# A change to a kernel

A Trainium2 kernel in Tile. Each change is traced through the code before it is run; then its result is given, and at the end why.

## The inputs

From the reference program:

~~~python
D_MODEL = 2048
BATCH = 1
SEQ = 128
DEPTH = 1
DEC_BATCH = 1
DEC_SEQ = 512
PAST_LEN = 128
GRID_W = 64
NORM_EPS = 1e-6
N_MOD = 6
GDN_HEADS = 8
GDN_DK = 128
GDN_DV = 128
GDN_CONV = 3
GDN_CHUNK = 64
MLA_HEADS = 8
MLA_Q_LORA = 512
MLA_KV_LORA = 512
MLA_NOPE = 128
MLA_ROPE = 64
MLA_DV = 128
MLA_QK = MLA_NOPE + MLA_ROPE
ROPE_THETA = 10000.0
Q_BLOCK = 128
D_FF = 5632
FFN_CONV = 3
GDN_QKV_W = GDN_HEADS * (2 * GDN_DK + GDN_DV)
GDN_OUT_W = GDN_HEADS * GDN_DV
MLA_OUT_W = MLA_HEADS * MLA_DV
MIX_W = GDN_OUT_W + MLA_OUT_W
IN_SPLITS = (GDN_QKV_W, GDN_OUT_W, 2 * GDN_HEADS, 2 * GDN_HEADS, MLA_Q_LORA, MLA_KV_LORA, MLA_ROPE)
IN_COLS = GDN_QKV_W + GDN_OUT_W + 4 * GDN_HEADS + MLA_Q_LORA + MLA_KV_LORA + MLA_ROPE
kernel_name = 'hybrid_gdn_mla_prefix_dit_step'
~~~

The reference program's inputs, by name, type and shape:

~~~text
x_prompt: float32 [1, 128, 2048]
x_sample: float32 [1, 512, 2048]
state_gdn: float32 [1, 1, 2, 8, 128, 128]
cache_mla_ckv: float32 [1, 1, 128, 512]
cache_mla_kpe: float32 [1, 1, 128, 64]
c: float32 [1, 2048]
c_ctx: float32 [2048]
w_ada: float32 [1, 2048, 12288]
b_ada: float32 [1, 12288]
norm1_g: float32 [1, 2048]
w_in: float32 [1, 2048, 5216]
gdn_conv_w: float32 [1, 3, 3072]
gdn_a_log: float32 [1, 2, 8]
gdn_dt_bias: float32 [1, 2, 8]
gdn_norm_g: float32 [1, 128]
mla_q_norm_g: float32 [1, 512]
mla_w_q_b: float32 [1, 512, 1536]
mla_kv_norm_g: float32 [1, 512]
mla_w_kv_b: float32 [1, 512, 2048]
w_out: float32 [1, 2048, 2048]
norm2_g: float32 [1, 2048]
w_up: float32 [1, 2048, 11264]
ffn_conv_w: float32 [1, 3, 11264]
ffn_conv_b: float32 [1, 11264]
w_down: float32 [1, 5632, 2048]
final_norm_g: float32 [2048]
~~~

## The kernel

This version passes the check below. Parts that the changes do not touch are left out, as marked.

~~~python
from contextlib import ExitStack
import concourse.bass as bass
import concourse.tile as tile
from concourse import bass_utils, mybir
from concourse._compat import with_exitstack
F32 = mybir.dt.float32
F32R = mybir.dt.float32r
AF = mybir.ActivationFunctionType
ALU = mybir.AluOpType
AX = mybir.AxisListType
PSUM = bass.MemoryType.PSUM
DRAM = bass.MemoryType.DRAM
P = 128
# ... lines 14 to 19 left out
NF = 44
C0 = 192
CH = 320
PW = 641
# ... lines 24 to 58 left out
def step_kernel(ctx: ExitStack, tc: tile.TileContext, a, dbg=None, stop=None):
# ... lines 60 to 86 left out
    g_d = dram.tile([NF, P, T], F32, name="g_d")
# ... lines 88 to 99 left out
    raws_, parts = {}, {}
# ... lines 101 to 107 left out
    def split_chunk(raw, n, pl, bufs, on_pool=False):
# ... lines 109 to 111 left out
        (pool if on_pool else dve).tensor_tensor(lo[:, :, 0:n], raw[:, :, 0:n], hi.bitcast(F32)[:, :, 0:n], ALU.subtract)
        return hi, lo
    def w_split(i):
        if i < len(plan) and i not in parts:
            w_load(i)
            parts[i] = split_chunk(*raws_[i], wp, 2, i in pooled)
    def w_next():
# ... lines 119 to 125 left out
        return parts.pop(i)
    bg = []
    def spawn(gen):
        bg.append([gen, 0])
    fill = {"step": 3.0, "due": 0.0, "gen": None}
    def fill_tick(n=1.0):
        if fill["gen"]:
            fill["due"] += n / fill["step"]
            while fill["due"] >= 1.0:
                fill["due"] -= 1.0
                next(fill["gen"], None)
    def tick():
        fill_tick()
        for e in list(bg):
# ... lines 140 to 142 left out
            try:
                e[1] = (next(e[0]) or 1) - 1
# ... lines 145 to 174 left out
    def tok_chunks(ps, ext=0):
        return [(ps[:, C0:TL], slice(0, CH)), (ps[:, TL:C0 + T + ext], slice(CH, T + ext))]
    def dense(movs, sink, ntile=2, before=None, alloc=None, ext=0):
        ps = [(alloc or ps_pair)(i) for i in range(ntile)]
# ... lines 179 to 193 left out
        act.activation(out, ps, AF.Ln, scale=inv, bias=epst)
        act.activation(out, out, AF.Exp, scale=-0.5)
    def col_sums(acc):
        ps = ps_pair(0)
# ... lines 198 to 208 left out
        ps = bank("ada_ps")
# ... lines 210 to 229 left out
    def modulated(x, rb, hi, lo, kt, scale, v):
# ... lines 231 to 234 left out
        (pool if kt % 2 else dve).tensor_tensor(lo[:, kt, 0:T], v, hi.bitcast(F32)[:, kt, 0:T], ALU.subtract)
    def gemv_fill(pl, jobs):
# ... lines 237 to 243 left out
        def finish(g, acc):
            ps = fill["ps"]()
# ... lines 246 to 297 left out
    fill["ps"] = lambda: bank("ada_ps")
    with tc.tile_pool(name="xp", bufs=1, side="right") as xp:
        cond = xp.tile([P, KT, 4], F32R, name="cond")
        dve.tensor_copy(cond[:, :, 0:2], csil)
        dve.tensor_tensor(cond[:, :, 2:4], csil, cond.bitcast(F32)[:, :, 0:2], ALU.subtract)
# ... lines 303 to 315 left out
        def part(j):
# ... lines 317 to 326 left out
        ps = [ps_pair(0), ps_pair(1), ps3.tile([P, 1024], F32, name="mm2")]
        for kg in range(4):
            for j in range(LA) if kg == 0 else ():
                part(j)
            for j in (2 * kg, 2 * kg + 1):
                part(j + LA)
# ... lines 333 to 344 left out
        fill["step"] = SH
        fill["gen"] = gemv_fill([xp, 2, 1], ada_jobs(2 * NSP, 16))
# ... lines 347 to 361 left out
        for _ in fill["gen"]:
            pass
        dve.tensor_copy(h_hi[:, :, T:T + 2], mod[:, 0:KT, :])
        dve.tensor_tensor(h_lo[:, :, T:T + 2], mod[:, 0:KT, :], h_hi.bitcast(F32)[:, :, T:T + 2], ALU.subtract)
# ... lines 366 to 372 left out
    fill["step"] = 3.5
    fpl = [fst.enter_context(tc.tile_pool(name="fpool", bufs=1, side="right")), 2, 1]
    fill["gen"] = gemv_fill(fpl,
                            [z_job(0, 4, a["w_z0"]), z_job(4, EZ, a["w_z1"])] + ada_jobs(32, 80))
    gz = hst.enter_context(tc.tile_pool(name="gz", bufs=1))
    gp = gst.enter_context(tc.tile_pool(name="gp", bufs=1, side="right"))
# ... lines 379 to 394 left out
    def biased(func, lat, ctx_, ps, rows=slice(0, P)):
# ... lines 396 to 413 left out
    def gates(ps):
# ... lines 415 to 435 left out
        dve.scalar_tensor_tensor(g, u, -1.0, e, ALU.add, ALU.subtract)
# ... lines 437 to 447 left out
        dve.tensor_tensor(gl_, g, gh.bitcast(F32), ALU.subtract)
# ... lines 449 to 457 left out
        dve.tensor_tensor(edec, pcv[:, 2], gc, ALU.subtract)
        act.activation(edec, edec, AF.Exp)
        act.activation(egl, pcv[:, 2], AF.Exp)
    def gdn(h, st):
# ... lines 462 to 618 left out
        def scaled(bs, pv, upd):
            vs = gp.tile([P, 2, P], F32, name="vs") if upd else None
            for d in range(2):
                if upd:
                    dve.tensor_scalar(vs[:, d, :], pv[:, d * P:(d + 1) * P], cc[:, 2, d, bs[d]:bs[d] + 1], None,
# ... lines 624 to 626 left out
            return vs
        def s_upd(bs, vs):
            pn = bank("s_ps")
            for d in range(2):
                pe.matmul(pn[:, d * P:(d + 1) * P], ktok[:, bs[d], :], vs[:, d, :], start=True, stop=True)
# ... lines 632 to 648 left out
        vs = scaled((4, 4), pvc, True)
        for s in range(4):
# ... lines 651 to 658 left out
            if s == 0:
                pn = s_upd((4, 4), vs)
# ... lines 661 to 671 left out
            vs = scaled(bs, pv, s < 3)
# ... lines 673 to 678 left out
            if s < 3:
                pn = s_upd(bs, vs)
# ... lines 681 to 717 left out
    def gdn_q(h, st):
# ... lines 719 to 724 left out
        pq = bank("q_ps")
        for b in range(5):
            pe.matmul(pq[:, b:b + 1], q2[:, blk(b)], ones[:, 0:1], start=True, stop=True)
        dve.tensor_scalar(st["sm"][:, 4, :], pq[:, 0:5], EPS, 128.0 * EPS, ALU.add, ALU.mult)
# ... lines 729 to 787 left out
    while not heads[H - 1].get("normed"):
# ... lines 789 to 804 left out
    def split(dst_hi, dst_lo, src):
        act.copy(dst_hi, src)
        dve.tensor_tensor(dst_lo, src, dst_hi.bitcast(F32), ALU.subtract)
# ... lines 808 to 837 left out
    fill["ps"] = lambda: bank2("ada_ps")
    fill["step"] = 1.0
# ... lines 840 to 856 left out
    def key_rope():
# ... lines 858 to 864 left out
        dve.tensor_tensor(krs[64:128, :], kr, krs.bitcast(F32)[0:64, :], ALU.subtract)
# ... lines 866 to 869 left out
    def p_rope(w, quad, i):
        ps = proj_ps()
# ... lines 872 to 878 left out
        for e in range(2):
# ... lines 880 to 884 left out
            dve.tensor_tensor(ql, rr[s, :], st_.bitcast(F32)[s, :], ALU.subtract)
            hd[4 * quad + 2 * i + e]["r"] = (st_, ql)
    def p_q(w, h, i):
        ps = proj_ps()
# ... lines 889 to 895 left out
        ps = proj_ps()
# ... lines 897 to 904 left out
        ps = proj_ps()
# ... lines 906 to 1015 left out
    for n, (h, x) in enumerate(steps):
# ... lines 1017 to 1023 left out
        if npiece:
            next(pieces, None)
# ... lines 1026 to 1028 left out
        fill_tick(ft)
        t_part(n, 2)
        if npiece:
            next(pieces, None)
        fill_tick(ft)
        a_part(n)
    mst.close()
    if stop == "mla":
        sp.dma_start(dbg("d_mix", (16, P, T)), mix_d)
        return
    nst = ctx.enter_context(ExitStack())
    nrm = nst.enter_context(tc.tile_pool(name="nrm", bufs=1))
    acc = nrm.tile([P, T], F32, name="acc2")
    def residual(x, ps, t, gate):
        for cc, sl in ((0, slice(0, TL)), (1, slice(TL, T))):
            dve.scalar_tensor_tensor(x[:, sl], ps[:, C0 + sl.start:C0 + sl.stop],
                                     mod[:, gate + t, cc:cc + 1], x[:, sl], ALU.mult, ALU.add)
    def sumsq(acc, sq, x, t):
        if t == 0:
            act.activation(acc, x, AF.Square)
        else:
            act.activation(sq, x, AF.Square)
            dve.tensor_tensor(acc, acc, sq, ALU.add)
    with tc.tile_pool(name="op", bufs=1) as op:
        m_hi = op.tile([P, KT, T], F32R, name="m_hi")
        m_lo = op.tile([P, KT, T], F32R, name="m_lo")
        ms, xt = {}, {}
        def m_load(k):
            if k < KT:
                ms[k] = op.tile([P, T], F32, tag="m", name="m", bufs=4)
                sp.dma_start(ms[k], mix_d[k])
        def x_load(t):
            if t < KT:
                xt[t] = op.tile([P, T], F32, tag="xt", name="xt", bufs=6)
                sp.dma_start(xt[t], a["x"][:, t, :])
        def m_split(kg):
            for k in range(4 * kg, 4 * kg + 4):
                if k == 0:
                    for k2 in range(4):
                        m_load(k2)
                split(m_hi[:, k, :], m_lo[:, k, :], ms.pop(k))
                m_load(k + 4)
            x_load(kg)
        fill["step"] = FW
        fpl[:] = [op, FB, 2]
        nps = [0]
        def three(i):
            nps[0] += 1
            return psa.tile([P, 1024], F32, tag="pj", name="pj", bufs=1) if nps[0] % 3 == 0 else ps_pair(nps[0] % 3 - 1)
        for p in range(8):
            def o_sink(i, ps):
                t = 2 * p + i
                x = xt.pop(t)
                residual(x, ps, t, 32)
                sp.dma_start(x2_d[t], x)
                sumsq(acc, op.tile([P, T], F32, tag="sq", name="sq3", bufs=2), x, t)
                x_load(t + 4)
            dense(lambda kt: (m_hi[:, kt, :], m_lo[:, kt, :]), o_sink, before=m_split if p == 0 else None, alloc=three)
        for _ in fill["gen"]:
            pass
    fill["gen"] = None
    sums = col_sums(acc)
    nst.close()
    fst.close()
    pst.close()
    psf = ctx.enter_context(tc.tile_pool(name="psf", bufs=2, space=PSUM))
    ust = ctx.enter_context(ExitStack())
    bp = ctx.enter_context(tc.tile_pool(name="bp", bufs=1))
    bt = [[bp.tile([P, 7, CH], F32R, name=f"b_{q}{j}") for q in ("hi", "lo")] for j in range(8)]
    P1, P2, P3, P4, P5, P6, P7 = 0, 1, 2, 3, 4, 5, 6
    def bset(i, j):
        return bt[j][0][:, i, :], bt[j][1][:, i, :]
    def sub(out, x, y):
        pool.tensor_tensor(out, x, y, ALU.subtract)
    wy = ctx.enter_context(tc.tile_pool(name="wy", bufs=1, side="right"))
    raw, us, vs = {}, {}, {}
    def u_load(t, pl=None):
        if t < 2 * NF:
            r1 = wp.tile([P, 4, 256], F32, tag="wraw", name="wraw")
            r2 = pl or wx.tile([P, 4, 256], F32, tag="wraw2", name="wraw2", bufs=2)
# ... lines 1109 to 1128 stand in the diff
        if p == NF:
            return None
        t = 2 * p + g // 3
        src = vs.pop(p) if g == 6 else (raw[t][1], raw[t][0], us.get(t))[g % 3]
# ... lines 1133 to 1142 stand in the diff
        rstd_bcast(rb, sums, 1.0 / D)
        xt = {}
        def x2_load(n):
            if n < KT:
                kt = (0, 8, 4, 12)[n // 4] + n % 4
                xt[kt] = hp2.tile([P, T], F32, tag="xt", name="x2t", bufs=XB)
                sp.dma_start(xt[kt], x2_d[kt])
        def modulated2(kt):
            x = xt[kt]
            (pool if kt % 2 else dve).tensor_tensor(x, x, rb, ALU.mult)
            for cc, sl in ((0, slice(0, TL)), (1, slice(TL, T))):
                act.activation(x[:, sl], x[:, sl], AF.Identity, scale=mod[:, 64 + kt, cc:cc + 1],
                               bias=mod[:, 48 + kt, cc:cc + 1])
            return x
        def b_sums(j):
            b1, b2 = xt.pop(j), xt.pop(8 + j)
            b11, b12, b21, b22 = b1[:, 0:CH], b1[:, CH:T], b2[:, 0:CH], b2[:, CH:T]
            t1 = hp2.tile([P, CH], F32, name="t1", bufs=2)
            sub(t1, b12, b11)
            t2 = hp2.tile([P, CH], F32, name="t2", bufs=2)
            sub(t2, b22, t1)
            sub(b12, b22, b12)
            sub(b21, t2, b21)
            for n, src in ((P5, t1), (P6, t2), (P7, b12), (P4, b21)):
                split(*bset(n, j), src)
        ps = [ps_pair(i) if i < 2 else psf.tile([P, 1024], F32, tag="dn", name="dn") for i in range(4)]
        for n in range(XB - 4):
            x2_load(n)
        for c in range(4):
            j0 = 4 * (c // 2)
            first, second = (P1, P7) if c % 2 == 0 else (P2, P3)
            for j in range(j0, j0 + 4):
                x = modulated2(j + 8 * (c % 2))
                split(*bset(first, j), x[:, 0:CH])
                split(*bset(second, j), x[:, CH:T])
                if c == 0:
                    x2_load(XB - 4 + j)
            for p in range(2):
                hi, lo = w_next()
                for k in range(4):
                    mh, ml = zip(bset(first, j0 + k), bset(second, j0 + k))
                    for q, (wt, m) in enumerate(((hi, mh), (hi, ml), (lo, mh))):
                        for i in range(2):
                            for (o, _), x in zip(tok_chunks(ps[2 * p + i]), m):
                                pe.matmul(o, wt[:, k, i * P:(i + 1) * P], x, start=c + k + q == 0,
                                          stop=c == 3 and k == 3 and q == 2)
            if c % 2:
                for j in range(j0, j0 + 4):
                    if j == JA:
                        u_load(4, wp.tile([P, 4, 256], F32, tag="wraw", name="wraw"))
                        w = u_prep(2, 0)
                        u_sums(4)
                    if j == JB:
                        w_g1 = u_prep(2, 1)
                    b_sums(j)
                    x2_load(XB + 2 * j)
                    x2_load(XB + 1 + 2 * j)
    cp = ctx.enter_context(tc.tile_pool(name="cp", bufs=1, side="right"))
    wst = ctx.enter_context(ExitStack())
    wx = wst.enter_context(tc.tile_pool(name="wx", bufs=1, side="right"))
    raws = []
    for name in ("rawa", "rawg"):
        r = cp.tile([P, 643], F32, name=name)
        for z in (0, 513, 642):
            pool.memset(r[:, z:z + 1], 0.0)
        raws.append(r)
    def fconv(i, j):
        dst = cp.tile([P, PW], F32, name="ca" if i == 0 else "cg")
        act.activation(dst, raws[i][:, 1:642], AF.Identity, scale=v1(V_FW + 88 + j), bias=v1(V_FB + j))
        dve.scalar_tensor_tensor(dst, raws[i][:, 0:641], v1(V_FW + j), dst, ALU.mult, ALU.add)
        dve.scalar_tensor_tensor(dst, raws[i][:, 2:643], v1(V_FW + 176 + j), dst, ALU.mult, ALU.add)
        return dst
    aa = {}
    def g_out(p):
        c, g = aa.pop(p)
        dve.tensor_tensor(g, g, c, ALU.mult)
        sp.dma_start(g_d[p, :, 0:TL], g[:, 0:TL])
        sp.dma_start(g_d[p, :, TL:T], g[:, TL + 1:T + 1])
    def plain_post(p):
        for i in range(2):
            act.copy(raws[i][:, 1:513], ps[2 * p + i][:, C0:C0 + TL])
            act.copy(raws[i][:, 514:642], ps[2 * p + i][:, C0 + TL:C0 + T])
        c, g = fconv(0, p), fconv(1, NF + p)
# ... lines 1226 to 1228 left out
    pq, tt = {}, {}
    def u_mm(p, g, w):
        if g < 3:
            pq[p, g] = ps_pair(g) if g < 2 else psf.tile([P, 1024], F32, tag="dn", name="dn")
        if g == 6:
            pq[p, 6] = psf.tile([P, 1024], F32, tag="dn", name="dn")
        jobs = []
        for u, n in enumerate((P6, P6) if g == 6 else ((P2, P4), (P1, P7), (P5, P3))[g % 3]):
            o = pq[p, 6][:, 0:CH] if g == 6 else pq[p, g % 3][:, 512 * u:512 * u + CH]
# ... lines 1238 to 1245 left out
    def u_post(p, g):
        if p < 2:
            return
        q24, q17, q53, q6 = (pq.get((p, n)) for n in (0, 1, 2, 6))
        half = (slice(0, CH), slice(512, 512 + CH))
        if g == 4:
            x = cp.tile([P, CH], F32, name="x")
            y = cp.tile([P, CH], F32, name="y")
            tt[p] = (x, y)
            act.copy(x, q17[:, half[0]])
            act.copy(y, q17[:, half[1]])
            dve.tensor_tensor(raws[0][:, 1:CH + 1], x, q24[:, half[0]], ALU.add)
            dve.tensor_tensor(raws[1][:, 1:CH + 1], y, q24[:, half[1]], ALU.subtract)
        if g == 6:
            x, y = tt.pop(p)
            z = cp.tile([P, CH], F32, name="z")
            dve.tensor_tensor(x, x, q6[:, half[0]], ALU.add)
            dve.tensor_tensor(z, x, q53[:, half[0]], ALU.add)
            pool.tensor_tensor(y, x, y, ALU.add)
            pool.tensor_tensor(raws[1][:, 1:CH + 1], raws[1][:, 1:CH + 1], x, ALU.add)
            for d, c in cols(raws[0]):
                dve.tensor_tensor(d, z[:, c], q53[:, 512 + c.start:512 + c.stop], ALU.add)
            tt[p] = y
        if g == 7:
            y = tt.pop(p)
            for d, c in cols(raws[1]):
                dve.tensor_tensor(d, y[:, c], q53[:, c], ALU.add)
            aa[p] = fconv(0, p)
            act.activation(aa[p], aa[p], AF.Silu)
        if g == 8:
            aa[p] = (aa[p], fconv(1, NF + p))
        if g == 9:
            g_out(p)
            for n in (0, 1, 2, 6):
                pq.pop((p, n))
# ... lines 1281 to 1286 left out
    def x_pieces(t, tok=slice(0, T)):
        parts = [(xw[t], slice(0, T))] if t in xw else [(xh[t][0], slice(0, CH)), (xh[t][1], slice(CH, T))]
        out = []
        for x, sl in parts:
# ... lines 1291 to 1303 left out
    def g_prep(j, tmp=None, eng=None):
# ... lines 1305 to 1308 left out
        for o, x, y in ((t1, b12, b11), (b12, b22, b12), (t2, b22, t1), (t4, t2, b21)):
            (eng or pool).tensor_tensor(o, x, y, ALU.subtract)
# ... lines 1311 to 1321 left out
    def d_sums(i):
        if i < len(order) and order[i][0] > 0:
            r = draw[i]
            ws[i] = s = wy.tile([P, 4, 256], F32, name=("us", "vs")[i % 2])[:, 0:3]
# ... lines 1326 to 1345 left out
    def plain(p, w):
        ps = [ps_pair(i) if p % 2 else psf.tile([P, 1024], F32, tag="dn", name="dn") for i in range(2)]
# ... lines 1348 to 1350 left out
        for n, (part, m) in enumerate(((0, 0), (0, 1), (1, 0))):
            for i in range(2):
                for k in range(4):
                    for (o, _), x in zip(tok_chunks(ps[i]), mov(k, m)):
                        pe.matmul(o, w[part][:, ((1, 3), (0, 2))[k // 2][i], k % 2 * P:k % 2 * P + P], x,
# ... lines 1356 to 1371 left out
        else:
            js = ((2, Q6), (0, Q5), (1, Q3))
        jobs = [(q, lambda h, k, m=m: h[:, m, k * P:k * P + P]) for m, q in js]
        for q, wt in jobs:
            for k in range(2):
                for m in range(2):
                    pe.matmul(dq[q], wt(w[0], k), bs[(2 * n + k) % 6][m][:, q, :], start=n == grp[0] and k + m == 0, stop=False)
        for q, wt in jobs:
            for k in range(2):
                pe.matmul(dq[q], wt(w[1], k), bs[(2 * n + k) % 6][0][:, q, :], start=False, stop=n == grp[-1] and k == 1)
        return dict(dq)
    def add(eng, out, x, y, op=ALU.add):
        eng.tensor_tensor(out, x, y, op)
    dt = {}
    def d_post(u, q):
        i, c = units[u]
        b, p, n = order[i]
        if n != blocks[b][1][-1]:
            return
        if c == "W":
            for t, ps in zip((2 * p, 2 * p + 1), q):
                for x, sl in x_pieces(t):
                    act.copy(x, ps[:, C0 + sl.start:C0 + sl.stop])
            return
        new = b == 1
        c11, c12, c21, c22 = (xh[2 * p + m // 2][m % 2] for m in range(4))
        if c == "R":
            x = cp.tile([P, CH], F32, name="x")
            y = cp.tile([P, CH], F32, name="y")
            dt[p] = (x, y)
            act.copy(x, q[Q1])
            act.copy(y, q[Q7])
            if new:
                add(dve, c11, x, q[Q2])
                dve.scalar_tensor_tensor(c21, y, -1.0, q[Q4], ALU.mult, ALU.subtract)
            else:
                add(dve, c11, c11, q[Q2])
                add(dve, c11, c11, q[Q1])
                add(dve, c21, c21, q[Q4], ALU.subtract)
            return
        x, y = dt.pop(p)
        add(dve, x, x, q[Q6], ALU.subtract)
        if new:
            add(dve, c12, x, q[Q5], ALU.subtract)
            add(pool, y, x, y)
            add(dve, c12, c12, q[Q3])
            add(pool, c21, c21, x, ALU.subtract)
            add(dve, c22, q[Q5], y, ALU.subtract)
        else:
            add(dve, y, y, x)
            add(dve, c12, c12, q[Q5], ALU.subtract)
            add(dve, c12, c12, q[Q3])
            add(dve, c22, c22, q[Q5])
            add(pool, c12, c12, x)
            add(pool, c21, c21, y, ALU.subtract)
            add(pool, c22, c22, y, ALU.subtract)
        if n == 10:
            finish.append(p)
    finish, sq, xres = [], {}, {}
    def residual2(p, half):
        if p == 0:
            sq["acc"] = cp.tile([P, PW], F32, name="ca")[:, 0:T]
        tok = (slice(0, CH), slice(CH, T))[half] if half is not None else slice(0, T)
        for t, xr in zip((2 * p, 2 * p + 1), xres[p]):
            for x, sl, cc in x_parts(t, tok):
                dve.scalar_tensor_tensor(x, x, mod[:, 80 + t, cc:cc + 1], xr[:, sl], ALU.mult, ALU.add)
            if p < 7:
                s2 = sq["acc"] if t == 0 else cp.tile([P, PW], F32, name="cg")[:, 0:T]
            else:
                s2 = sq[t]
            for x, sl in x_pieces(t, tok):
                act.activation(s2[:, sl], x, AF.Square)
            if 0 < t < 14:
                pool.tensor_tensor(sq["acc"], sq["acc"], s2, ALU.add)
    def r_load(p):
        if p < 8:
            xres[p] = [pools["dx"].tile([P, T], F32, tag="graw", name="graw", bufs=4) for _ in range(2)]
            for i in range(2):
                sp.dma_start(xres[p][i], x2_d[2 * p + i])
    plain_post(0)
# ... lines 1452 to 1457 stand in the diff
                u_load(2 * p + g // 3 + 2)
            w2 = u_prep(p, g + 1) if (p, g) != (2, 0) else w_g1
            u_mm(p, g, w)
# ... lines 1461 to 1472 stand in the diff
        if n == 5:
            d_load(0)
        if n < 6:
            w2 = u_prep(p, seq[n + 1])
        else:
            d_load(1)
            w2 = d_prep(0)
        if n == 5:
            wst.close()
# ... lines 1482 to 1487 stand in the diff
    xw.update({t: xf[t // 3][:, t % 3 * T:t % 3 * T + T] for t in range(12)})
    xh.update({t: (x[:, 0:CH], x[:, CH:T]) for t, x in xw.items()})
    xh.update({12 + i: (xf[2 * i][:, 3 * T:7 * CH], xf[2 * i + 1][:, 3 * T:7 * CH]) for i in range(2)})
    for t in (14, 15):
        xw[t] = pools["dx"].tile([P, T], F32, name=f"xw{t}")
        xh[t] = (xw[t][:, 0:CH], xw[t][:, CH:T])
    def g_first(j):
        g_load(j)
        b1, b2 = graw[j]
        yield
        tmp = bp.tile([P, 7 * CH], F32, tag=f"b_hi{2 + j}", name=f"t_hi{2 + j}")
        t12, t4 = tmp[:, 0:T], tmp[:, T:T + CH]
        hi, lo = bs[j]
        split(hi[:, Q1, :], lo[:, Q1, :], b1[:, 0:CH])
        split(*(t[:, Q7, :] for t in bs[4 + j]), b1[:, CH:T])
        split(*(t[:, Q2:Q3 + 1, :].rearrange("p n c -> p (n c)") for t in bs[j]), b2)
        yield
        g = g_prep(j, (t12, t4), dve)
        next(g)
        yield
        for n in ((Q7,), (Q4,), (Q5, Q6)):
            src = {Q7: b1[:, CH:T], Q4: t4, Q5: t12}[n[0]]
            split(*(t[:, n[0]:n[-1] + 1, :].rearrange("p n c -> p (n c)") for t in bs[j]), src)
            yield
        bs[2 + j][0] = bp.tile([P, 7, CH], F32R, tag=f"b_hi{2 + j}", name=f"b_hi{2 + j}")
    early = [g_first(j) for j in range(2)]
    for g in early * 2:
        next(g)
    for g in (4, 6, 7, 8, 9):
        u_post(p, g)
    def g_steps():
        for g in early:
            next(g)
            yield True
        for g in early:
            for _ in g:
                yield True
        for m in range(2, 4):
            g_load(m)
        yield True
        for c in range(1, 11):
            gens = [g_prep(2 * c), g_prep(2 * c + 1)]
            for g in gens:
                next(g)
                yield True
            while c == 10 and block[0] < 9:
                yield False
            for g in gens:
                for _ in g:
                    yield True
            if c < 10:
                for m in range(2):
                    g_load(2 * c + 2 + m)
            for _ in range(3 if c == 9 else 0):
                yield True
            while c < 9 and block[0] < c:
                yield False
    block = [0]
    prep = g_steps()
    for u in range(len(units)):
        b, p, n = order[units[u][0]]
        block[0] = b
        w2 = d_prep(u + 1)
        q = d_mm(u, w)
        w = w2
        if u:
            d_post(u - 1, q0)
        q0 = q
        if finish and units[u][1] == "S":
            done = finish.pop(0)
            residual2(done, None)
            r_load(done + 2)
        for _ in range({0: 5, 9: 2}.get(b, 1)):
            next(prep, None)
        if b == 9 and p == 0 and units[u] == (units[u][0], "R") and n == 10:
            for _ in prep:
                pass
            r_load(0)
            r_load(1)
    d_post(len(units) - 1, q0)
# ... lines 1568 to 1580 left out
def _layout(i):
# ... lines 1582 to 1633 left out
    w = i["w_up"][0].reshape(4, 4, P, 2, NF, P)
    out["w_up"] = w.transpose(4, 0, 2, 1, 3, 5).reshape(NF, 4, P, 4, 256)
# ... lines 1636 to 1660 left out
~~~

## The check

Each version is built for the chip and then run in the instruction-level simulator with its race detector on. The run must end, and the outputs must be finite and agree with the reference within bounds. A version can fail by a data race, a semaphore race, a deadlock, NaN or inf, wrong values, a read of memory that it has not written, or a refusal by the build. The simulator fills memory that was never written with NaN and refuses most reads of bytes that still belong to an earlier tile. Tile gives a tile its slot at its first write; tiles of one tag take their slots in the order in which the code first writes them, while other ready work may be reordered; a deadlock over slots is found when the kernel is built.

## Change 1, to the kernel above

~~~diff
--- before.py
+++ after.py
@@ -1109,20 +1109,23 @@
             sp.dma_start(r1, a["w_up"][t // 2, t % 2])
             sp.dma_start(r2, a["w_up"][t // 2, 2 + t % 2])
             raw[t] = (r1, r2)
-    def u_sums(t):
-        if t >= 2 * NF:
+    def u_sums(t, parts=(0, 1)):
+        if not 4 <= t < 2 * NF:
             return
         r1, r2 = raw[t]
         a11, a21, a12, a22 = r1[:, :, 0:P], r1[:, :, P:256], r2[:, :, 0:P], r2[:, :, P:256]
-        us[t] = wy.tile([P, 4, 256], F32, name="us")
-        if t % 2 == 0:
-            vs[t // 2] = wy.tile([P, 4, 256], F32, name="vs")
+        if 0 in parts:
+            us[t] = wy.tile([P, 4, 256], F32, name="us")
         s1, s4 = us[t][:, :, 0:P], us[t][:, :, P:256]
-        s2 = vs[t // 2][:, :, (t % 2) * P:(t % 2) * P + P]
-        pool.tensor_tensor(s1, a21, a22, ALU.add)
-        sub(a21, a11, a21)
-        sub(s2, s1, a11)
-        sub(s4, a12, s2)
+        if 0 in parts:
+            dve.tensor_tensor(s1, a21, a22, ALU.add)
+            dve.tensor_tensor(a21, a11, a21, ALU.subtract)
+        if 1 in parts:
+            if t % 2 == 0:
+                vs[t // 2] = wy.tile([P, 4, 256], F32, name="vs")
+            s2 = vs[t // 2][:, :, (t % 2) * P:(t % 2) * P + P]
+            dve.tensor_tensor(s2, s1, a11, ALU.subtract)
+            dve.tensor_tensor(s4, a12, s2, ALU.subtract)
     def u_prep(p, g):
         if g == 7:
             p, g = p + 1, 0
@@ -1133,10 +1136,6 @@
         hi = wp.tile([P, 4, 256], F32R, tag="whi", name="whi")
         lo = wp.tile([P, 4, 256], F32R, tag="wlo", name="wlo")
         split(hi, lo, src)
-        if g == 2:
-            u_sums(t + 1)
-        if g == 6:
-            u_sums(2 * p + 2)
         return hi, lo
     with tc.tile_pool(name="hp2", bufs=1, side="right") as hp2:
         rb = hp2.tile([P, T], F32, name="rb3")
@@ -1452,6 +1451,7 @@
     plain_post(1)
     fill["gen"] = gemv_fill([wst.enter_context(tc.tile_pool(name="fp2", bufs=1, side="right")), 2, 1], ada_jobs(80, 96))
     u_load(5)
+    U_POSTS = {0: (6,), 1: (7,), 2: (), 3: (8,), 4: (), 5: (4,), 6: ()}
     for p in range(2, NF - 1):
         for g in range(7):
             if g in (2, 5):
@@ -1461,12 +1461,14 @@
             w = w2
             if g == 6:
                 fill["ps"] = lambda: pq[p, 6][:, 512:1024]
-            if g == 6 or g == 4 and p > 2:
+            if g == 6 or g == 2 and p > 2:
                 next(fill["gen"], None)
-            if g < 4:
-                u_post(p - 1, g + 6)
-            if g == 5:
-                u_post(p, 4)
+            for n in U_POSTS[g]:
+                u_post(p if n == 4 else p - 1, n)
+            for t, part in {2: ((2 * p + 1, 0),), 4: ((2 * p + 1, 1),), 5: ((2 * p + 2, 0),), 6: ((2 * p + 2, 1),)}.get(g, ()):
+                u_sums(t, (part,))
+            if g == 4:
+                u_post(p - 1, 9)
     p = NF - 1
     seq = (0, 1, 2, 6, 3, 4, 5)
     for n, g in enumerate(seq):
@@ -1482,6 +1484,8 @@
             pools["dx"] = ctx.enter_context(tc.tile_pool(name="dx", bufs=1, side="right"))
         u_mm(p, g, w)
         w = w2
+        if n == 1:
+            u_sums(2 * p + 1)
         if n < 4:
             u_post(p - 1, n + 6)
     xf = [bp.tile([P, 7 * CH], F32, tag=f"b_{q}{j}", name=f"x_{q}{j}") for j in (6, 7) for q in ("hi", "lo")]
~~~

### Trace

1. The diff, hunk by hunk.
 - `u_sums(t, parts=(0, 1))`: the guard becomes `4 <= t < 2 * NF`. Part 0 allocates `us[t]`, writes `s1` and rewrites `a21` in `raw[t][0]`. Part 1 allocates `vs[t // 2]` on even t and writes `s2` and `s4`. All four subtractions and additions move from pool to dve.
 - `u_prep`: the calls `u_sums(t + 1)` at g == 2 and `u_sums(2 * p + 2)` at g == 6 are removed.
 - `U_POSTS` is added before the main loop.
 - Main loop: the second fill step moves from g == 4 to g == 2. The posts of pair p-1 move to g = 0, 1, 3, 4. The sums are called after `u_mm`: (2p+1, 0) at g = 2, (2p+1, 1) at g = 4, (2p+2, 0) at g = 5, (2p+2, 1) at g = 6.
 - Last pair: `u_sums(2 * p + 1)` runs at n == 1.
 Buffers touched: tags `us` and `vs` in `wy` (bufs=1), `wraw`/`wraw2`, `raws`, and the PSUM tiles in `pq`.

2. What each group reads. `src = vs.pop(p) if g == 6 else (raw[t][1], raw[t][0], us.get(t))[g % 3]` with `t = 2 * p + g // 3`.
 - g = 0: r2 of 2p. g = 1: r1 of 2p, which needs the rewritten `a21`. g = 2: `us[2p]`.
 - g = 3: r2 of 2p+1. g = 4: r1 of 2p+1. g = 5: `us[2p+1]`.
 - g = 6: `vs[p]`.
 `split(hi, lo, src)` reads all of src: `hi` is `[P, 4, 256]`, so both 128-column halves of a `us` tile are read, `s1` (columns 0:128) and `s4` (128:256).

3. Entry to the loop. `u_load(4, ...)`, `w = u_prep(2, 0)`, `u_sums(4)`, then `w_g1 = u_prep(2, 1)`. With the default parts, `us[4]` has both halves, `a21` of raw[4] is rewritten before g = 1 reads it provided JA comes no later than JB in the j order, which is the passing version's order too, and `vs[2]` has its first half. The new guard `4 <= t` admits t = 4. Closed by the default `parts=(0, 1)`.

4. Trip p = 2, g = 0: `w2` is `w_g1`, and `u_mm(2, 0, w)` runs. g = 1: `u_prep(2, 2)` splits `us[4]`, fully written. Nothing in the sums dictionary for g = 0 or 1.

5. Trip p = 2, g = 2: `u_load(6)`, then `u_prep(2, 3)` splits raw[5][1], which is untouched r2. After `u_mm`, `u_sums(5, (0,))` makes `us[5]` in the single `us` slot. The last reader of `us[4]` was the split in step 4, earlier in program order, so the slot can be handed over. It writes `s1 = us[5][:, :, 0:P]` and `a21`. Nothing writes `us[5][:, :, P:256]` yet.

6. Trip p = 2, g = 3: `u_prep(2, 4)` splits raw[5][0]. Is `a21` already a11 - a21? Yes, by part 0 at g = 2, one trip earlier. No sums at g = 3.

7. Trip p = 2, g = 4: the first statement is `w2 = u_prep(p, g + 1)`, that is `u_prep(2, 5)`: t = 2*2 + 5//3 = 5, g % 3 = 2, so src = `us[5]`. The split reads columns 0:256. Has `s4` been written? The only writer is `dve.tensor_tensor(s4, a12, s2, ALU.subtract)` in part 1, and `4: ((2 * p + 1, 1),)` calls that after `u_prep` and `u_mm` of this same trip. In the old code `u_sums(5)` ran whole inside `u_prep(2, 2)`, well before. So the read of columns 128:256 precedes their write in program order.

8. Could Tile reorder the write before the read? Its dependencies come from the order of tracing: the later write of `s4` is a write after a read and is made to wait for the split. The split therefore runs first on every schedule. Could the bytes be valid anyway? The slot last held `us[4]`, whose `s4` is another tile's data; only the `s1` half belongs to `us[5]`. The check refuses most reads of bytes that still belong to an earlier tile. Could a left-out line rescue it? `u_prep` is wholly visible, with the hunks covering its head and tail, and the printed loop shows the order of `u_prep` and `u_mm`. The suspicion stands.

9. A later trip repeats it: p = 20, g = 4 reads `us[41]` before part 1 of t = 41. For even t the order is sound: part 0 of 2p+2 at g = 5, part 1 at g = 6, while `u_prep(p, 7)` (g = 0 of the next pair) reads only r2, and groups 1 and 2 follow at the next pair's g = 0 and 1. The new `vs[p+1]` is made at g = 6, after `vs.pop(p)` was split at g = 5, so that slot is free.

10. The last pair, p = 43: n = 0 prepares g = 1 from raw[86], summed at p = 42, g = 5. n = 1 prepares g = 2 from `us[86]`, then `u_sums(87)` with both parts. n = 2 prepares g = 6 from `vs[43]`, now complete. Later groups 4 and 5 find their data. Closed by the call at n == 1 standing before the trip n == 2.

11. Engine legality of the moves: dve reads and writes SBUF F32 with all operands starting at partition 0, so the two inputs share a quadrant. No PSUM operand is involved in `u_sums`. The Trainium skill's warning about a Vector instruction whose two SBUF inputs start in different quadrants does not apply.

12. The posts. g = 0 runs post 6, g = 1 post 7, g = 3 post 8, g = 4 post 9, all for p-1; post 4 of p runs at g = 5. Does post 4 overwrite `raws` too early? It writes `raws[0]` and `raws[1]` after `fconv(1, ...)` of p-1 at g = 3, so the order holds in the trace. At p = 2 the posts for p-1 = 1 return at `if p < 2`. At p = 43, post 6 to 9 of 42 run at n = 0 to 3 and `tt` holds its entry from post 4 at g = 5.
 Are the popped `pq` tiles a problem? Post 7 of p-1 reads q53 at g = 1, and `u_mm(p, 2)` takes its new `dn` tile at g = 2 afterwards. Dependencies are tracked and no reader is moved past that point.

13. The fill step at g == 2: `fill["ps"]` is a lambda over the current p, and `pq[p, 6]` does not exist until g == 6. The same was so at g == 4, and the alternation with g == 6 is unchanged. When `finish` is called lies in left-out lines, so this is not decided here.

14. Weighing. The one certain fault is the split of `us[5]` at p = 2, g = 4, before part 1 has written its upper half; it is met on every schedule in the first pair of the loop. It should show as a refused read of bytes left from `us[4]`. Were the stale bytes allowed through, P3 would take wrong weights and the values would be wrong, but the refusal comes first. The forecast is a failure by reading another tile's data.

Verdict before the run: it reads memory that it has not written, or goes out of bounds (chance of passing: 3 in 100).

### Result

The version read memory that it had not written, or went out of bounds.

~~~text
RuntimeError: Attempt to read data for sbuf tensor us_16142 (id: 1651) accessed memory that's potentially conflicting with
  - us_15949 (line 1118, id: 1627)
~~~

## Trying a fix

Step 7 found this fault, and step 8 its stale half: `us_16142` (id 1651) is the tile being read, and `us_15949` (id 1627, line 1118) is the earlier owner of its bytes. Part 1 of tile 2p+1 must precede `u_prep(p, 5)`; g == 3 supplies that and keeps the two parts apart.

~~~diff
--- before.py
+++ after.py
@@ -1466,5 +1466,5 @@
             for n in U_POSTS[g]:
                 u_post(p if n == 4 else p - 1, n)
-            for t, part in {2: ((2 * p + 1, 0),), 4: ((2 * p + 1, 1),), 5: ((2 * p + 2, 0),), 6: ((2 * p + 2, 1),)}.get(g, ()):
+            for t, part in {2: ((2 * p + 1, 0),), 3: ((2 * p + 1, 1),), 5: ((2 * p + 2, 0),), 6: ((2 * p + 2, 1),)}.get(g, ()):
                 u_sums(t, (part,))
             if g == 4:
~~~

Part 1 at g == 3 writes `s4` before the g == 4 trip splits `us[2p+1]`, and it completes `vs[p]` before the split at g == 5. Its inputs `a11` and `a12` are live, since `u_load(2 * p + 3)` comes only at g == 5, and so is `s1`, since part 0 of 2p+2 takes the `us` slot only at g == 5. Even tiles and the last pair are already in order. No tile or byte is added. The remaining risk is a second fault in the moved posts or the moved fill step, whose generator is partly left out; their slot orders look sound. Chance of passing: 90 in 100.

The patched version passed the check.

The run confirms the cause: moving part 1 of tile 2p+1 to g == 3 alone lets the version pass, though it was not run on a chip. The patch cures the order and adds no excess. It gives up only the later slot: part 1 now shares a trip with post 8 instead of post 9. Calling part 1 at g == 4 ahead of `u_prep`, or at g == 2, would also write `s4` in time.

## Why change 1 failed

The rule that decides the case is the check's: most reads of bytes that still belong to an earlier tile are refused, this split's among them, and `wy` keeps one slot for `us`. Before the change, `u_prep` at g == 2 called the whole of `u_sums(t + 1)`, ahead of group 5.

A chip would be harmed too (not run): stale `s4` columns of the preceding even tile would enter group 5's weights in every pair of the loop.

The trace in hindsight. Step 7 decided it, and step 8 added that no reordering rescues the read; both hold.

Step 3 leaned on JA and JB, whose values are left out. Step 13 left `finish` open, as its lines are left out; the patched version keeps the fill step at g == 2 and passed, so no missing `pq[p, 6]` stopped it there. The moved posts of step 12 and the last pair of step 10 are likewise borne out by that pass, though no run tested either alone.

To carry over. When a software-pipelined producer is split into parts and moved out of the prefetch call, list for each trip the prefetch that runs first and confirm every column it reads was written earlier in program order, in an earlier trip or ahead of the prefetch in the same trip, since the unwritten half of a tile in a reused slot still holds an earlier tile's bytes.
